# A change to a kernel

A Trainium2 kernel in Tile. Each change is traced through the code before it is run; then its result is given, and at the end why.

## The inputs

From the reference program:

~~~python
D_MODEL = 1024
BATCH = 1
SEQ = 512
DEPTH = 1
EPS = 1e-6
GLA_HEADS = 4
GLA_HDK = 48
GLA_HDV = 96
GLA_DK = GLA_HEADS * GLA_HDK
GLA_DV = GLA_HEADS * GLA_HDV
GLA_LR = 16
GLA_TAU = 16.0
GLA_CHUNK = 64
SB_HEADS = 6
SB_HD = 64
SB_W = SB_HEADS * SB_HD
SB_BLOCK = 128
POOL_WINDOWS = (2, 4, 8, 16)
POOL_GROUPS = 4
POOL_GC = 64
POOL_W = POOL_GROUPS * POOL_GC
POOL_MAX = 16
D_MIX = GLA_DV + SB_W + POOL_W
PROJ_SIZES = (GLA_DK, GLA_DK, GLA_DV, GLA_DV, GLA_LR, SB_W, SB_W, SB_W, POOL_W)
D_PROJ = GLA_DK * 2 + GLA_DV * 2 + GLA_LR + SB_W * 3 + POOL_W
MOE_GROUPS = 4
MOE_EPG = 8
N_EXPERTS = MOE_GROUPS * MOE_EPG
MOE_TOPK = 2
D_EXPERT = 256
PLE_DIM = 256
kernel_name = "hybrid_gla_stickbreak_pool_hmoe"
_drawn_inputs = setup_inputs
def setup_inputs(seed: int = 0) -> dict:
    key = jax.random.key(seed)
    ks = jax.random.split(key, 24)
    L, D = DEPTH, D_MODEL
    nrm = lambda k, shape, s: jax.random.normal(k, shape, jnp.float32) * s
    gain = lambda k, shape: 1.0 + 0.02 * jax.random.normal(k, shape, jnp.float32)
    return {
        "x": nrm(ks[0], (BATCH, SEQ, D), 1.0),
        "p": nrm(ks[1], (DEPTH, BATCH, SEQ, PLE_DIM), 1.0),
        "norm1_g": gain(ks[2], (L, D)),
        "w_in": nrm(ks[3], (L, D, D_PROJ), D ** -0.5),
        "gla_w_lr2": nrm(ks[4], (L, GLA_LR, GLA_DK), GLA_LR ** -0.5),
        "gla_b_lr": nrm(ks[5], (L, GLA_DK), 0.1),
        "gla_norm_g": gain(ks[6], (L, GLA_HDV)),
        "pool_w": nrm(ks[7], (L, POOL_GROUPS, POOL_GC, POOL_GC), POOL_GC ** -0.5),
        "pool_scale": gain(ks[8], (L, POOL_W)),
        "w_out": nrm(ks[9], (L, D_MIX, D), D_MIX ** -0.5),
        "norm2_g": gain(ks[10], (L, D)),
        "router_group_w": nrm(ks[11], (L, D, MOE_GROUPS), D ** -0.5),
        "router_group_b": nrm(ks[12], (L, MOE_GROUPS), 0.01),
        "router_exp_w": nrm(ks[13], (L, D, N_EXPERTS), D ** -0.5),
        "router_exp_b": nrm(ks[14], (L, N_EXPERTS), 0.01),
        "exp_w_gate": nrm(ks[15], (L, N_EXPERTS, D, D_EXPERT), D ** -0.5),
        "exp_w_up": nrm(ks[16], (L, N_EXPERTS, D, D_EXPERT), D ** -0.5),
        "exp_w_down": nrm(ks[17], (L, N_EXPERTS, D_EXPERT, D), D_EXPERT ** -0.5),
        "ple_norm_g": gain(ks[18], (L, D)),
        "ple_gate_w": nrm(ks[19], (L, D, D), D ** -0.5),
        "ple_gate_b": nrm(ks[20], (L, D), 0.01),
        "ple_proj_w": nrm(ks[21], (L, PLE_DIM, D), PLE_DIM ** -0.5),
        "final_norm_g": gain(ks[22], (D,)),
    }
def setup_inputs(seed=0):
    import zlib
    import numpy as np
    out = dict(_drawn_inputs(seed))
    spreads = {}
    factors = {'gla_norm_g': 14.157,
     'pool_scale': 11.63,
     'router_group_b': 8.0,
     'router_exp_b': 18.707,
     'ple_norm_g': 64.0,
     'ple_gate_b': 64.0,
     'final_norm_g': 8.01,
     'norm2_g': 4.388}
    for name, (base, spread) in spreads.items():
        noise = np.random.default_rng([zlib.crc32(name.encode()), seed]).standard_normal(out[name].shape)
        drawn = base * np.exp(spread * noise) if base else spread * noise
        out[name] = __import__('jax').numpy.asarray(drawn.astype(out[name].dtype))
    for name, factor in factors.items():
        out[name] = (out[name] * factor).astype(out[name].dtype)
    return out
~~~

## The kernel

This version passes the check below. Parts that the changes do not touch are left out, as marked.

~~~python
from contextlib import ExitStack, nullcontext
import concourse.bass as bass
import concourse.tile as tile
from concourse import mybir
from concourse._compat import with_exitstack
F32 = mybir.dt.float32
F32R = mybir.dt.float32r
BF = mybir.dt.bfloat16
I32 = mybir.dt.int32
U32 = mybir.dt.uint32
U8 = mybir.dt.uint8
AF = mybir.ActivationFunctionType
ALU = mybir.AluOpType
PSUM = bass.MemoryType.PSUM
P = 128
S = 512
D = 1024
NT = S // P
KC = D // P
EPS = 1e-6
NWP = 5
WO_EARLY = (4, 5, 6, 7)
WO_LATE = (3, 0, 1, 2)
ON_POOL = (0, 3, 7)
W_IN = (384, 400, 384, 384, 256, 384, 384)
FILL = (8, 3, 0, 1, 0, 1, 0, 1, 0, 1, 1, 1, 4, 2, 2, 2, 9)
# ... lines 27 to 32 stand in the diff
class Banks:
    USES = {"pj": (0, 1, 2), "z": (3, 4, 5, 6), "po": (7,),
            "pe": (0, 1, 2), "gu": (0, 1), "dn": (2, 3), "sc": (4, 5), "s4": (4, 5, 2, 3), "pg": (0, 1, 2, 3),
            "xt": (6,), "ht": (7,)}
    def __init__(self, pool):
        self.pool, self.n = pool, {}
    def __call__(self, name, use):
        i = self.n[use] = self.n.get(use, -1) + 1
        banks = self.USES[use]
        return self.pool.tile([P, 512], F32, name=name, tag=f"b{banks[i % len(banks)]}")
def rsqrt_cols(nc, pool, ms, n, tag, K):
    r = pool.tile([P, n], F32, name=tag, tag=tag, bufs=2)
    nc.gpsimd.tensor_tensor(r, ms, K["mhalf"][:, :n], ALU.pow)
    return r
def split(nc, h, l, src):
    nc.scalar.activation(h, src, AF.Copy)
    nc.vector.tensor_tensor(l, src, h.bitcast(F32), ALU.subtract)
def out_proj(nc, K, mixh, mixl, hf, t, ks):
    p = K["ps"]("po", "pj")
    n = 0
    ts_, hs = slice(t * P, (t + 1) * P), slice(hf * 512, hf * 512 + 512)
    for i, k in enumerate(ks):
        for a, b in ((mixh, 0), (mixh, 1), (mixl, 0)):
            nc.tensor.matmul(p, a[k][:, ts_], K["wo"][k][:, b, hs], start=(n == 0), stop=(n == 3 * len(ks) - 1))
            n += 1
        if i < len(ks) - 1:
            yield
    y = K["h1"][t][:, hs]
    nc.vector.tensor_tensor(y, y, p, ALU.add)
    yield
def mixers(ctx, tc, A, K, dbg):
    nc = tc.nc
    V, SC, PE, G = nc.vector, nc.scalar, nc.tensor, nc.gpsimd
    ident, mix, ps = K["ident"], K["mix"], K["ps"]
    sv = mix.tile([P, NT, 512], F32, name="sv", tag="m0")[:, :, :384]
    chunk = {}
    for i, js in ((3, (2, 3)), (1, (4, 5)), (2, (6, 7))):
        m = mix.tile([P, len(js), 2, S], F32R, name="mx", tag=f"m{i}")
        for n, j in enumerate(js):
# ... lines 72 to 75 left out
    pp = pctx.enter_context(tc.tile_pool(name="proj", bufs=1, side="left"))
    gectx = ExitStack()
    ge = gectx.enter_context(tc.tile_pool(name="ge", bufs=1, side="right"))
    gqT = ge.tile([P, 2, S], F32, name="gqT")
    gkT = ge.tile([P, 2, S], F32, name="gkT")
# ... lines 81 to 93 left out
    sb = sbctx.enter_context(tc.tile_pool(name="sb", bufs=1, side="right"))
    half = lambda name: sb.tile([P, 16 + S], F32, name=name, tag="half", bufs=4)
    sqk = {}
    skl = K["eu"].tile([P, 3, S], F32R, name="skl", tag="u7")
# ... lines 98 to 101 left out
    def pj():
        return ps("pj", "pj")
    def pz():
        return ps("z", "z")
    xh = [pp.tile([P, S], F32R, name=f"xh{i}") for i in range(KC)]
    xl = [pp.tile([P, S], F32R, name=f"xl{i}") for i in range(KC)]
# ... lines 108 to 117 stand in the diff
                split(nc, w[:, 0], w[:, 1], raw)
                wp.append(w)
    def piece(j, k):
        load_w(4 * j + k // 2 + NWP)
        w = wp[4 * j + k // 2]
        return w[:, 0, k % 2], w[:, 1, k % 2]
    xr = []
    for k in range(KC):
        tag, n = ("half", 4) if k < 7 else ("a", 2)
        xr.append(e_tile() if k < 3 else sb.tile([P, S], F32, name="xr", tag=tag, bufs=n))
        ld = nc.sync.dma_start(xr[k], A["xT"][k])
        if k % 2 == 0:
            load_w(k // 2 + 1)
        SC.activation(xh[k], xr[k], AF.Copy, scale=g1[:, k:k + 1])
        V.scalar_tensor_tensor(xl[k], xr[k], g1[:, k:k + 1], xh[k].bitcast(F32), ALU.mult, ALU.subtract)
    for k in range(KC):
        SC.activation(xr[k], xr[k], AF.Square)
        if k > 1:
            (G if k % 2 else V).tensor_tensor(xr[k % 2], xr[k % 2], xr[k], ALU.add)
    V.tensor_tensor(xr[0], xr[0], xr[1], ALU.add)
    with tc.issue_after(ld.ins):
        nc.sync.dma_start(ident, A["ident"])
        tri = sb.tile([P, 1280], F32, name="tri", tag="tl", bufs=2)[:, :256]
        nc.sync.dma_start(tri, A["triangles"])
        nc.sync.dma_start(mask, A["mask"])
        nc.sync.dma_start(wlr2, A["w_lr2"])
        nc.sync.dma_start(wpool, A["pool_w"])
        nc.sync.dma_start(pcol, A["pool_cols"])
        nc.sync.dma_start(pcorr, A["pool_corr"])
        nc.sync.dma_start(gng, bcast(A["gla_g"]))
    onec = pp.tile([P, 1], F32, name="onec")
    V.memset(onec, 1.0)
    ms = pp.tile([P, NT], F32, name="ms")
# ... lines 151 to 158 stand in the diff
    def rms_cols():
        pm = ps("pm", "po")
        for t in range(NT):
            PE.matmul(pm[:, t:t + 1], xr[0][:, t * P:(t + 1) * P], onec, start=True, stop=True)
        V.tensor_scalar(ms, pm[:, :NT], 1.0 / D, EPS, ALU.mult, ALU.add)
        G.tensor_tensor(rs, ms, K["mhalf"][:, :NT], ALU.pow)
    def rms_row():
        pr = ps("pr", "po")
        for t in range(NT):
            PE.transpose(pr[:, t * P:(t + 1) * P], rs[:, t:t + 1].to_broadcast([P, P]), ident)
        SC.activation(R, pr, AF.Copy)
    def proj_T(j, blocks, at={}):
        p = [pj() for _ in blocks]
        n = 0
        for k in range(KC):
            at.get(k, int)()
            wh, wl = piece(j, k)
            for a, b in ((wh, xh), (wh, xl), (wl, xh)):
                for (i, _, _), q in zip(blocks, p):
                    PE.matmul(q, a[:, i * P:(i + 1) * P], b[k], start=(n == 0), stop=(n == 3 * KC - 1))
                n += 1
        def rest():
            for (_, out, scale), q in zip(blocks, p):
                if isinstance(out, list):
                    for i, o in enumerate(out):
                        V.tensor_tensor(o, q[64 * i:64 * i + 64], R[64 * i:64 * i + 64], ALU.mult)
                elif scale is None:
                    V.tensor_tensor(out, q, R, ALU.mult)
                else:
                    V.scalar_tensor_tensor(out, q, scale, R, ALU.mult, ALU.mult)
        return rest
    def proj_tok(j, out, at={}, lr=None):
        p = [pz() if j == 1 else pj() for _ in range(3)] + [ps("po", "po") if j == 6 else pz()]
        n = 0
        for k in range(KC):
            at.get(k, int)()
            wh, wl = piece(j, k)
            for a, b in ((xh, wh), (xh, wl), (xl, wh)):
                for t in range(NT):
                    PE.matmul(p[t][:, :W_IN[j]], a[k][:, t * P:(t + 1) * P], b, start=(n == 0), stop=(n == 3 * KC - 1))
                n += 1
        for t in range(NT):
            SC.activation(out[:, t, :], p[t][:, :384], AF.Copy, scale=rs[:, t:t + 1])
            if lr is not None:
                SC.activation(lr[:, t, :16], p[t][:, 384:400], AF.Copy, scale=rs[:, t:t + 1])
    off = {2: 0, 3: 256, 1: 384, 0: 768}
    def sb_head(h, out):
        c, i0 = h // 2, h % 2
        own = slice(64 * i0, 64 * i0 + 64)
        q, kk, kl = sqk[c][:, i0], sqk[c][:, 2 + i0], skl[own, c]
        th = sb.tile([P, 1280], F32R, name="th", tag="th", bufs=2)
        tl = sb.tile([P, 1280], F32R, name="tl", tag="tl", bufs=2)
        a = out[i0] = sb.tile([P, 1280], F32, name="a", tag="a", bufs=2)
# ... lines 212 to 215 left out
        for blocks in ((2, 3), (1,), (0,)):
            z = ps("z", "z")
# ... lines 218 to 270 left out
    def pool_mix(c, u):
# ... lines 272 to 274 left out
        for i, d in enumerate(steps):
            nxt = w[i % 2]
            lo = 64 if i == len(steps) - 1 else 0
# ... lines 278 to 287 left out
        SC.activation(y, p, AF.Copy, scale=pcol[:, 2 + c:3 + c])
# ... lines 289 to 291 left out
        SC.activation(tmp, tmp, AF.Exp, scale=-1.0)
        SC.activation(tmp, tmp, AF.Ln, bias=1.0)
# ... lines 294 to 306 left out
    def qk(j, *which, at={}):
        src = [half("sq")[:, :S] for _ in which]
        out = proj_T(j, [(i, x, 0.125 if kind == "q" else None) for x, (i, kind, c) in zip(src, which)], at)
        def rest():
            out()
            for x, (i, kind, c) in zip(src, which):
                if c not in sqk:
                    sqk[c] = K["eu"].tile([P, 4, S], F32R, name="sqk", tag=f"u{4 + c}")
                for e in range(2):
                    own, other = slice(64 * e, 64 * e + 64), slice(64 - 64 * e, 128 - 64 * e)
                    if kind == "q":
                        q = sqk[c][:, e]
                        SC.activation(q[own], x[own], AF.Copy)
                        V.tensor_tensor(q[other], x[own], q[own].bitcast(F32), ALU.subtract)
                    else:
                        k = sqk[c][:, 2 + e]
                        SC.activation(k[own], x[own], AF.Copy)
                        SC.activation(k[other], x[own], AF.Copy)
                        V.tensor_tensor(skl[own, c], x[own], k[own].bitcast(F32), ALU.subtract)
        return rest
    with tc.manual_schedule(engines={mybir.EngineType.PE}):
        warm(9)
        rest = qk(0, (0, "q", 0), (1, "k", 0), (2, "q", 1), at={7: rms_cols})
# ... lines 330 to 361 left out
        for hf in range(2):
# ... lines 363 to 368 left out
    hp = ctx.enter_context(tc.tile_pool(name="hp", bufs=1, side="left"))
    h1 = K["h1"] = [hp.tile([P, D], F32, name=f"h1_{t}") for t in range(NT)]
# ... lines 371 to 374 left out
        for _ in range(n):
# ... lines 376 to 395 left out
    pe.enter_context(tc.manual_schedule(engines={mybir.EngineType.PE}))
# ... lines 397 to 434 left out
    for n in range(7):
# ... lines 436 to 441 left out
        for c in range(2):
            if n == 0:
                V.tensor_copy(ST[:, c, 0], p[:, c, :96])
            else:
                V.scalar_tensor_tensor(ST[:, c, n], ST[:, c, n - 1], E1[:, c, n * 64 + 63:n * 64 + 64], p[:, c, :96],
                                       ALU.mult, ALU.add)
        fill(FILL[2 + n])
    def heads(t):
        p = pz()
        for h in range(4):
            for par in range(2):
                r = slice(64 * par, 64 * par + 64)
                PE.matmul(p[r, 96 * h:96 * h + 96], att[h][r, t], gv[r, t, 96 * h:96 * h + 96],
                          start=(h == 0), stop=False, skip_group_check=True)
        for h in range(4):
            for par in range(2):
                n, c, i = 2 * t + par, h // 2, h % 2
                if n == 0:
                    continue
                PE.matmul(p[64 * par:64 * par + 64, 96 * h:96 * h + 96], gq2[i][:, c, n * 64:n * 64 + 64], ST[:, c, n - 1],
                          start=False, stop=False, skip_group_check=True)
        SC.activation(o[:, t, :], p[:, :384], AF.Copy)
        for h in range(4):
            SC.activation(spf[:, (h % 2) * 96:(h % 2) * 96 + 96], p[:, 96 * h:96 * h + 96], AF.Square, accum_out=oms[:, t, h:h + 1])
        V.tensor_scalar(oms[:, t], oms[:, t], 1.0 / 96, EPS, ALU.mult, ALU.add)
        ors = rsqrt_cols(nc, gl, oms[:, t], 4, "ors", K)
        V.tensor_tensor(hv(o[:, t]), hv(o[:, t]), ors[:, :, None].to_broadcast([P, 4, 96]), ALU.mult)
        V.tensor_tensor(o[:, t], gs[:, t], o[:, t], ALU.mult)
    def finish(t):
        p = ps("pt", "z")
        for c in range(3):
            PE.transpose(p[:, c * P:(c + 1) * P], o[:, t, c * P:(c + 1) * P], ident)
        pv = p[:, :384].rearrange("p (c n) -> p c n", c=3)
        ts_ = slice(t * P, (t + 1) * P)
        SC.activation(m[:, :, 0, ts_], pv[:, :2], AF.Copy)
        SC.activation(mixh[2][:, ts_], pv[:, 2], AF.Copy)
        V.tensor_tensor(m[:, :, 1, ts_], pv[:, :2], m[:, :, 0, ts_].bitcast(F32), ALU.subtract)
        V.tensor_tensor(mixl[2][:, ts_], pv[:, 2], mixh[2][:, ts_].bitcast(F32), ALU.subtract)
# ... lines 480 to 482 left out
    m = mix.tile([P, 2, 2, S], F32R, name="mx", tag="m0")
    for j in range(2):
        mixh[j], mixl[j] = m[:, j, 0], m[:, j, 1]
    for t in range(NT):
        finish(t)
        fill(FILL[13 + t])
    pe.close()
    if dbg:
        for i in range(8):
            dbg(f"mixh{i}", mixh[i].bitcast(F32))
            dbg(f"mixl{i}", mixl[i].bitcast(F32))
# ... lines 494 to 496 left out
def body(tc, A, out, dbg=None, stage=9):
    nc = tc.nc
    G = nc.gpsimd
    with ExitStack() as ctx:
        K = {}
        per = ctx.enter_context(tc.tile_pool(name="per", bufs=1, side="left"))
        K["mix"] = ctx.enter_context(tc.tile_pool(name="mix", bufs=1, side="right"))
        K["ident"] = per.tile([P, P], F32, name="ident")
        K["mhalf"] = per.tile([P, 16], F32, name="mhalf")
        G.memset(K["mhalf"], -0.5)
# ... lines 507 to 512 stand in the diff
def ffn(ctx, tc, A, K, mixh, mixl, out, dbg, stage):
    nc = tc.nc
# ... lines 515 to 521 stand in the diff
    ur = ctx.enter_context(tc.tile_pool(name="ur", bufs=1, side="right"))
    h1 = K["h1"]
    ring = [(ul, f"u{i}") for i in range(3, NL)] + [(K["eu"], f"u{k}") for k in WO_EARLY]
    ring += [(ul, "u2")] + [(ur, f"u{i}") for i in range(NR)]
    raw_slots = ring[NL - 4], (ul, "u2")
    wo_slots = [(ul, "u0"), (ul, "u1"), (mix, "m1"), (mix, "m2")]
    ring += wo_slots[:2]
    slot_of = {}
    def unit(dt, shape, slot=None):
        slot = slot or ring.pop(0)
        u = slot[0].tile(shape, dt, name="unit", tag=slot[1])
        slot_of[id(u)] = slot, u
        return u
    def free(*us):
        ring.extend(slot_of[id(u)][0] for u in us)
    def big(n, dt=F32, shape=(P, D)):
        return mw.tile(list(shape), dt, name="big", tag=f"big{n}")
    def xt_half(hf, dt=F32):
        return mw.tile([P, 4, P], dt, name="xT", tag=f"xT{hf}")
    order = ExitStack()
    order.enter_context(tc.manual_schedule(engines={mybir.EngineType.SP}))
    g2c = cw.tile([P, KC], F32, name="g2c")
    rw = cw.tile([P, KC, 36], F32, name="rw", tag="rw")
    rb = mw.tile([P, 36], F32, name="rb")
    cm = cw.tile([P, 3, P], BF, name="cm")
    io = cw.tile([P, 104], F32, name="io")
# ... lines 548 to 554 stand in the diff
        raws = [unit(F32, [P, 2, D], slot) for slot in raw_slots]
        for i, k in enumerate(WO_LATE):
            raw = raws[i // 2][:, i % 2]
            nc.sync.dma_start(raw, A["w_out"][k])
            wo[k] = unit(F32R, [P, 2, D], wo_slots[i])
            SC.activation(wo[k][:, 0], raw, AF.Copy)
            (V if i >= 2 else G).tensor_tensor(wo[k][:, 1], raw, wo[k][:, 0].bitcast(F32), ALU.subtract)
    def part(hf, t, ks):
        for _ in out_proj(nc, K, mixh, mixl, hf, t, ks):
            pass
    slab, loads = {}, []
    def load_units(m=96):
        while ring and m and len(slab) < 96:
            n, m = len(slab), m - 1
            n = n - n % 6 + (0, 3, 1, 4, 2, 5)[n % 6]
            slab[n] = unit(F32, [P, 2048])
            loads.append(nc.sync.dma_start(slab[n], A["w_exp"][n // 3, n % 3]).ins)
# ... lines 572 to 576 left out
    nc.sync.dma_start(g2c, A["norm2_c"])
    nc.sync.dma_start(rw, A["router_w"])
    nc.sync.dma_start(cmf, A["count_m"])
    nc.sync.dma_start(io, A["iotas"])
    nc.sync.dma_start(g3c, A["ple_norm_c"])
    load_units(3)
    nc.sync.dma_start(rb, bcast(A["router_b"]))
    load_units(2)
    pT = big(0)
    nc.sync.dma_start(pT, A["pT"])
    pW = unit(F32, [P, 2, D])
    nc.sync.dma_start(pW, A["ple_proj_w"])
    eo = [mix.tile([P, 2, D], F32, name="eo", tag=m) for m in ("m2", "m1")]
    def ple_steps():
        for j in range(8):
            t, hf = j // 2, j % 2
            p = ps("pe", "pe")
            for k in range(2):
                PE.matmul(p, pT[:, k * S + t * P:k * S + (t + 1) * P], pW[:, k, hf * 512:hf * 512 + 512], start=(k == 0), stop=(k == 1))
                if k:
                    e = SC.activation(eo[t // 2][:, t % 2, hf * 512:hf * 512 + 512], p, AF.Copy)
                yield e if k else None
    ple_left = ple_steps()
    def ple(n):
        return [next(ple_left) for _ in range(n)][-1]
    V.tensor_copy(cm.rearrange("p a b -> p (a b)"), cmf)
# ... lines 603 to 609 stand in the diff
    gp = mw.tile([P, NT, 8], F32, name="gp")
    V.memset(gp, -3.0e38)
    def small(name, n, dt=F32, bufs=2):
        return mw.tile([P, n], dt, name=name, tag=name, bufs=bufs)
    def zt(name):
        return ps(name, "z")
    rt_in = {}
    xg = []
    def route_in(t, hf):
        if hf == 0:
            rt_in[t] = small("ms2", 2), {}, ps("pl", "po")
        ms2, hT, pl = rt_in[t]
        hs = slice(hf * 512, hf * 512 + 512)
        p = zt("xt")
        for k in range(4):
            PE.transpose(p[:, k * P:(k + 1) * P], h1[t][:, (4 * hf + k) * P:(4 * hf + k + 1) * P], ident)
        hT[hf] = xt_half(hf)
        SC.activation(hT[hf].rearrange("p k n -> p (k n)"), p, AF.Copy)
        junk = mw.tile([P, 512], BF, name="junk", tag="hidT")
        SC.activation(junk, h1[t][:, hs], AF.Square, accum_out=ms2[:, hf:hf + 1])
    def logits(t, hf):
        ms2, hT, pl = rt_in[t]
        for k in range(4 * hf, 4 * hf + 4):
            PE.matmul(pl[:, :36], hT[hf][:, k % 4], rw[:, k], start=(k == 0), stop=(k == KC - 1))
    def route(t):
        (ms2, hT, pl), ms = rt_in[t], small("ms", 1)
        V.tensor_tensor(ms, ms2[:, 0:1], ms2[:, 1:2], ALU.add)
        V.tensor_scalar(ms, ms, 1.0 / D, EPS, ALU.mult, ALU.add)
        r = rsqrt_cols(nc, mw, ms, 1, "rs2", K)
        tn = xg[1] if t == NT - 1 else big(1)
        SC.activation(tn, h1[t], AF.Copy, scale=r)
        nc.sync.dma_start(tnd[t * P:(t + 1) * P, :], tn)
        yield
        lg = small("lg", 32)
        V.scalar_tensor_tensor(gp[:, t, :4], pl[:, :4], r, rb[:, :4], ALU.mult, ALU.add)
        V.scalar_tensor_tensor(lg, pl[:, 4:36], r, rb[:, 4:], ALU.mult, ALU.add)
        yield
        g8, gi = small("g8", 8, bufs=3), small("gi", 8, U32)
# ... lines 648 to 651 left out
        gf, oh = small("gf", 1), small("oh4", 4)
        V.tensor_copy(gf, gi[:, 0:1])
        yield
        V.tensor_scalar(oh, iota32[:, :4], gf, None, ALU.is_equal)
        V.tensor_scalar(gf, gf, 8.0, None, ALU.mult)
        yield
        pr, ein = small("pr", 32), small("ein", 8)
        V.tensor_tensor(pr.rearrange("p (g e) -> p g e", g=4), lg.rearrange("p (g e) -> p g e", g=4),
                        oh[:, :, None].to_broadcast([P, 4, 8]), ALU.mult)
        yield
        V.tensor_reduce(ein, pr.rearrange("p (g e) -> p e g", g=4), AX, ALU.add)
        yield
        e8, ei = small("e8", 8, bufs=3), small("ei", 8, U32)
# ... lines 665 to 668 left out
        id2 = small("id2", 2, bufs=3)
        V.tensor_scalar(id2, ei[:, 0:2], gf, None, ALU.add)
        yield
        c0 = small("c0", 32, bufs=3)
        V.tensor_scalar(c0, iota32, id2[:, 0:1], None, ALU.is_equal)
        yield
        V.scalar_tensor_tensor(Ab[:, t], iota32, id2[:, 1:2], c0, ALU.is_equal, ALU.add)
        chosen[t] = g8, e8, id2, c0
    def position(t):
# ... lines 678 to 681 left out
        V.scalar_tensor_tensor(posA[:, t], Ab[:, t], -1024.0, pp[:, :32], ALU.mult, ALU.add)
    def weights(t, g8, e8, id2, c0):
        few = small("few", 8, bufs=3)
        ngm, d, ed, gsum = (few[:, i:i + 1] for i in range(4))
        ge = few[:, 4:]
        V.tensor_scalar(ngm, g8[:, 0:1], -1.0, None, ALU.mult)
        V.tensor_tensor(d, e8[:, 1:2], e8[:, 0:1], ALU.subtract)
        SC.activation(ge, gp[:, t, :4], AF.Exp, bias=ngm, accum_out=gsum)
        SC.activation(ed, d, AF.Exp)
        yield
        wk, den = small("wk", 2), small("den", 1)
# ... lines 693 to 698 stand in the diff
        rt = lambda i: Rt[:, t, :, 2 * i:2 * i + 2]
        pe = lambda a: a.rearrange("p (i e) -> p i e", e=2)
        V.tensor_copy(rt(0), pe(cw))
        V.tensor_tensor(pe(c0), pe(cw), rt(0), ALU.subtract)
        V.tensor_copy(rt(1), pe(c0))
# ... lines 704 to 706 left out
    def run(steps, n=99):
        for _ in range(n):
# ... lines 709 to 711 left out
    with tc.manual_schedule(engines={mybir.EngineType.PE}):
        for hf in range(2):
# ... lines 714 to 728 left out
        ring.append((mix, "m3"))
        logits(*halves[-3])
        route_in(*halves[-1])
    if dbg:
        for t in range(NT):
            dbg(f"h1{t}", h1[t])
        dbg("posA", posA.rearrange("p t e -> p (t e)"))
# ... lines 736 to 744 stand in the diff
    xTs = {}
    def slot_sums(i, c0, c1):
        p = ps("sl", "ht")
        for t in range(NT):
            PE.matmul(p[:, c0:c1], Dm[i][:, t].rearrange("p e s -> p (e s)"), Rt[:, t, i, c0:c1], start=(t == 0), stop=(t == NT - 1))
        V.tensor_copy(SL[:, i % 4, c0:c1], p[:, c0:c1])
    def one_hot(i, t):
        if t == 0:
            Dm[i] = mw.tile([P, NT, 2, 64], BF, name="Dm", tag="Dm")
# ... lines 754 to 760 stand in the diff
                             bounds_check=S - 1, oob_is_err=False)
    def slots_of(i):
        for t in range(NT):
            one_hot(i, t)
# ... lines 765 to 774 stand in the diff
        for k in range(4):
            PE.transpose(p[:, k * P:(k + 1) * P], xg[i % 2][:, (4 * hf + k) * P:(4 * hf + k + 1) * P], ident)
        V.tensor_tensor(xTs[i, hf], p.rearrange("p (a b) -> p a b", a=4),
                        g2c[:, 4 * hf:4 * hf + 4, None].to_broadcast([P, 4, P]), ALU.mult)
    hid_, out_, DTs = {}, {}, {}
    def gate_up(i, between):
        w = [[slab[6 * i + 3 * e + j] for j in range(3)] for e in range(2)]
        gu = ps("gu", "gu")
        for k in range(KC):
            for e in range(2):
                PE.matmul(gu[64 * e:64 * e + 64], xTs[i, k // 4][:, k % 4, 64 * e:64 * e + 64], w[e][k // 4][:, 512 * (k % 4):512 * (k % 4) + 512],
                          start=(k == 0), stop=(k == KC - 1))
            if k < KC - 1:
                between(k)
        sg, hid = mw.tile([P, 256], F32, name="sg", tag="hidT"), cw.tile([P, 256], F32, name="hid", tag="rw")
        SC.activation(sg, gu[:, :256], AF.Silu)
        V.scalar_tensor_tensor(hid, sg, wsl[:, i:i + 1], gu[:, 256:], ALU.mult, ALU.mult)
        hid_[i] = w, hid
        between(KC - 1)
    def onehot_T(i):
# ... lines 795 to 813 stand in the diff
                for e in range(2):
# ... lines 815 to 843 stand in the diff
        if k in ON_POOL:
            G.tensor_tensor(raw, raw, g.to_broadcast([P, D]), ALU.mult)
            G.tensor_tensor(w[:, 1], raw, w[:, 0].bitcast(F32), ALU.subtract)
        else:
            V.scalar_tensor_tensor(w[:, 1], raw, g, w[:, 0].bitcast(F32), ALU.mult, ALU.subtract)
    order.enter_context(tc.manual_schedule(engines={mybir.EngineType.PE}))
    with tc.manual_schedule(engines={mybir.EngineType.DVE}):
# ... lines 851 to 872 left out
        G.memset(xg[1], 0.0)
# ... lines 874 to 883 left out
    for hf in range(2):
        gather_T(0, hf)
    done = ple(1)
    with tc.issue_after(done.ins):
        SC.preload_act_table_set("silu_and_others")
    free(pW)
    hold = dram.tile([1, 1], I32, name="hold")
    nc.sync.dma_start(hold, idx[:1, 1:2])
# ... lines 892 to 941 stand in the diff
            V.tensor_scalar(ms, m, 1.0 / D, EPS, ALU.mult, ALU.add)
        else:
            V.scalar_tensor_tensor(ms, m, 1.0 / D, ms, ALU.mult, ALU.add)
        return ms
# ... lines 946 to 952 stand in the diff
        hs = slice(hf * 512, hf * 512 + 512)
        SC.activation(hT[t][:, 0, hs], p, AF.Copy)
        return lambda: V.tensor_tensor(hT[t][:, 1, hs], p, hT[t][:, 0, hs].bitcast(F32), ALU.subtract)
    def rms(t):
        m2 = small("pm", 2)
        for hf in range(2):
            SC.activation(junk[:, hf], h1[t][:, hf * 512:hf * 512 + 512], AF.Square, accum_out=m2[:, hf:hf + 1])
        ms = mean_sq(mean_sq(None, m2[:, 0:1]), m2[:, 1:2])
        rh[t] = rsqrt_cols(nc, mw, ms, 1, "rsp", K)
    def prep(t):
        for hf in range(2):
            turn(t, hf)()
        rms(t)
    def gate(t, p, k, hs, ab, start, stop):
        ks = slice(k * P, k * P + P)
        for n, (a, b) in enumerate(ab):
            PE.matmul(p, hT[t][:, a, ks], gw[k][:, b, hs], start=start and n == 0, stop=stop and n == len(ab) - 1)
    def finish(t, pieces, first=lambda j, p, hs: None):
        m, ms, ot = small("lm", 4), None, big(t % 2)
        h3 = [h3s[:, 2 * (t % 2) + hf] for hf in range(2)]
        for j, (hf, c, n, p) in enumerate(pieces):
            hs = slice(hf * 512 + c, hf * 512 + c + n)
            first(j, p, hs)
            g = h3[hf][:, c:c + n]
            V.scalar_tensor_tensor(g, p, rh[t], rows[:, 0, hs], ALU.mult, ALU.add)
            SC.activation(g, g, AF.Sigmoid)
            V.tensor_tensor(g, g, eo[t // 2][:, t % 2, hs], ALU.mult)
            V.tensor_tensor(g, g, h1[t][:, hs], ALU.add)
            SC.activation(junk[:, hf, c:c + n], g, AF.Square, accum_out=m[:, j:j + 1])
            V.tensor_tensor(ot[:, hs], g, rows[:, 1, hs], ALU.mult)
            ms = mean_sq(ms, m[:, j:j + 1])
        r = rsqrt_cols(nc, mw, ms, 1, "rsl", K)
        SC.activation(ot[:, :512], ot[:, :512], AF.Copy, scale=r)
        nc.scalar.dma_start(out[t * P:(t + 1) * P, :512], ot[:, :512])
        V.tensor_scalar(ot[:, 512:], ot[:, 512:], r, None, ALU.mult)
        nc.sync.dma_start(out[t * P:(t + 1) * P, 512:], ot[:, 512:])
    def last(t, at={}):
        def products(j, p, hs):
            for k in range(KC):
                at.get((j, k), int)()
# ... lines 993 to 1067 stand in the diff
    V.scalar_tensor_tensor(cws, posA, CAP - 1024.0, cws, ALU.is_ge, ALU.mult)
    om, on = mw.tile([P, 1], BF, name="om"), mw.tile([1, 1], I32, name="on")
    omx = small("omx", 1)
    V.tensor_reduce(omx, cws, mybir.AxisListType.XY, ALU.max)
    V.tensor_scalar(om, omx, 0.0, None, ALU.is_gt)
    po = ps("pov", "xt")
# ... lines 1074 to 1076 left out
    def overflow():
        ocd = dram.tile([32, P, NT], F32, name="ocd")
        for t in range(NT):
            nc.sync.dma_start(ocd.rearrange("e p t -> p e t")[:, :, t], cws[:, t])
        with tc.For_i(0, 32, 1) as e:
            w = [unit(F32, [P, 2048], ov_slots[j]) for j in range(3)]
            for j in range(3):
                nc.sync.dma_start(w[j], A["w_exp"][bass.ds(e, 1), j].rearrange("o p n -> (o p) n"))
            oc = mw.tile([P, NT], F32, name="oc")
            nc.sync.dma_start(oc, ocd[bass.ds(e, 1)].rearrange("o p n -> (o p) n"))
            for t in range(NT):
                xr = big(0)
                nc.sync.dma_start(xr, tnd[t * P:(t + 1) * P, :])
                xT = [xt_half(hf) for hf in range(2)]
                for hf in range(2):
                    p = ps("xt", "xt")
# ... lines 1093 to 1096 left out
                gu = ps("gu", "gu")
                for k in range(KC):
                    PE.matmul(gu, xT[k // 4][:, k % 4], w[k // 4][:, 512 * (k % 4):512 * (k % 4) + 512], start=(k == 0), stop=(k == KC - 1))
                sg, hid = mw.tile([P, 256], F32, name="sg", tag="hidT"), cw.tile([P, 256], F32, name="hid", tag="rw")
                SC.activation(sg, gu[:, :256], AF.Silu)
                V.scalar_tensor_tensor(hid, sg, oc[:, t:t + 1], gu[:, 256:], ALU.mult, ALU.mult)
                pT = ps("ht", "ht")[:, :256].rearrange("p (f n) -> p f n", f=2)
                hT = mw.tile([P, 2, P], F32, name="hidT", tag="hidT")
                for f in range(2):
                    PE.transpose(pT[:, f], hid[:, f * P:(f + 1) * P], ident)
                SC.activation(hT, pT, AF.Copy)
                for hf in range(2):
                    dn = ps("dn", "dn")
                    for f in range(2):
                        PE.matmul(dn, hT[:, f], w[2][:, 1024 * f + 512 * hf:1024 * f + 512 * hf + 512],
                                  start=(f == 0), stop=(f == 1))
                    y = h1[t][:, 512 * hf:512 * hf + 512]
# ... lines 1114 to 1121 stand in the diff
    g = {k: np.asarray(v) for k, v in inp.items()}
    d = {}
    x = g["x"].reshape(S, D)
    d["x"] = x
    d["xT"] = np.ascontiguousarray(x.T.reshape(KC, P, S))
    cols = lambda v: np.ascontiguousarray(v.reshape(-1, P).T)
# ... lines 1128 to 1131 left out
    for s in sizes:
        parts.append(w[:, off:off + s])
# ... lines 1134 to 1143 left out
    d["w_in"] = np.zeros((7, P, KC, 400), f)
    for j, c in enumerate(chunks):
        d["w_in"][j, :, :, :W_IN[j]] = np.concatenate(c, 1).reshape(KC, P, W_IN[j]).transpose(1, 0, 2)
    wl = np.zeros((4, 32, 256), f)
# ... lines 1148 to 1150 left out
    wp = np.zeros((P, 2, P), f)
    for i in range(4):
        r = slice(64 * (i % 2), 64 * (i % 2) + 64)
        wp[r, i // 2, r] = g["pool_w"][0, i]
    d["pool_w"] = wp
# ... lines 1156 to 1163 left out
    same = (i[:, None] // 64) == (i[None, :] // 64)
# ... lines 1165 to 1167 left out
    d["w_out"] = g["w_out"][0].reshape(KC, P, D)
    d["norm2_c"] = cols(g["norm2_g"])
    rw = np.concatenate([g["router_group_w"][0], g["router_exp_w"][0]], 1)
    d["router_w"] = np.ascontiguousarray(rw.reshape(KC, P, 36).transpose(1, 0, 2))
# ... lines 1172 to 1176 left out
    io = np.zeros((P, 104), f)
# ... lines 1178 to 1199 left out
def kernel(**inputs):
# ... lines 1201 to 1205 left out
    arrays, A = {}, {}
    for n, a in packed.items():
        a = np.ascontiguousarray(a)
        arrays[f"in_{n}_dram"] = a
        A[n] = nc.dram_tensor(f"in_{n}_dram", a.shape, mybir.dt.from_np(a.dtype), kind="ExternalInput").ap()
# ... lines 1211 to 1215 left out
~~~

## The check

Each version is built for the chip and then run in the instruction-level simulator with its race detector on. The run must end, and the outputs must be finite and agree with the reference within bounds. A version can fail by a data race, a semaphore race, a deadlock, NaN or inf, wrong values, a read of memory that it has not written, or a refusal by the build. The simulator fills memory that was never written with NaN and refuses most reads of bytes that still belong to an earlier tile. Tile gives a tile its slot at its first write; tiles of one tag take their slots in the order in which the code first writes them, while other ready work may be reordered; a deadlock over slots is found when the kernel is built.

## Change 1, to the kernel above

~~~diff
--- before.py
+++ after.py
@@ -27,6 +27,7 @@
 PLE = (2, 1, 2, 3, 1, 2)
 AHEAD = 3
 NR, NL = 4, 9
+CLEAR = (9, 10, 11, 12)
 CAP = 64
 def bcast(ap, parts=P):
     return bass.AP(tensor=ap.tensor, offset=ap.offset, ap=[[0, parts]] + [list(a) for a in ap.ap])
@@ -108,10 +109,15 @@
     g1 = pp.tile([P, KC], F32, name="g1")
     nc.scalar.dma_start(g1, A["norm1_g"])
     wp = []
+    zeros = K["eu"].tile([P, 2048], F32, name="zero", tag="u6")
+    G.memset(zeros[:, 256:], 0.0)
     def load_w(upto):
         with tc.high_priority() if len(wp) > 3 else nullcontext():
             while len(wp) < min(upto, 28):
                 j, k0 = len(wp) // 4, 2 * (len(wp) % 4)
+                if len(wp) in CLEAR:
+                    n = 256 * CLEAR.index(len(wp))
+                    nc.sync.dma_start(K["yd"][n:n + 256, :].rearrange("(p a) n -> p (a n)", a=2), zeros)
                 raw = pp.tile([P, 2, 400], F32, name="wraw", tag="wraw", bufs=3)[:, :, :W_IN[j]]
                 nc.sync.dma_start(raw, A["w_in"][j][:, k0:k0 + 2, :W_IN[j]])
                 w = pp.tile([P, 2, 2, 400], F32R, name="wp", tag="wp", bufs=NWP)[:, :, :, :W_IN[j]]
@@ -151,8 +157,8 @@
     rs = pp.tile([P, NT], F32, name="rs")
     R = pp.tile([P, S], F32, name="R")
     def warm(n):
-        z = K["eu"].tile([P, 512], BF, name="zero", tag="u6")
-        V.memset(z, 0.0)
+        V.memset(zeros[:, :256], 0.0)
+        z = zeros.bitcast(BF)[:, :512]
         p = pj()
         for _ in range(n):
             PE.matmul(p, z[:, :P], z, start=True, stop=True)
@@ -507,6 +513,8 @@
         K["eu"] = ctx.enter_context(tc.tile_pool(name="eu", bufs=1, side="left"))
         K["ps"] = Banks(ctx.enter_context(tc.tile_pool(name="ps", bufs=1, space=PSUM)))
         nc.scalar.preload_act_table_set("natural_log_exp_and_others")
+        K["dram"] = ctx.enter_context(tc.tile_pool(name="dram", bufs=1, space=bass.MemoryType.DRAM))
+        K["yd"] = K["dram"].tile([2 * S, D], F32, name="yd")
         mixh, mixl = mixers(ctx, tc, A, K, dbg)
         if stage >= 1:
             ffn(ctx, tc, A, K, mixh, mixl, out, dbg, stage)
@@ -515,7 +523,7 @@
     V, SC, PE, G = nc.vector, nc.scalar, nc.tensor, nc.gpsimd
     AX = mybir.AxisListType.X
     ident, mix = K["ident"], K["mix"]
-    dram = ctx.enter_context(tc.tile_pool(name="dram", bufs=1, space=bass.MemoryType.DRAM))
+    dram, yd = K["dram"], K["yd"]
     ul = ctx.enter_context(tc.tile_pool(name="ul", bufs=1, side="left"))
     cw = ctx.enter_context(tc.tile_pool(name="cw", bufs=1, side="left"))
     mw = ctx.enter_context(tc.tile_pool(name="mw", bufs=1, side="left"))
@@ -548,7 +556,7 @@
     g3c = cw.tile([P, KC], F32, name="g3c")
     stri, ones, identb = cm[:, 0], cm[:, 1], cm[:, 2]
     iota32, iota64 = io[:, 0:32], io[:, 32:96]
-    cmf = cw.tile([P, 384], F32, name="cmf", tag="cmf")
+    cmf = cw.tile([P, 448], F32, name="cmf", tag="cmf")[:, :384]
     ps = K["ps"]
     wo = K["wo"]
     def load_wo():
@@ -603,7 +611,7 @@
     V.tensor_tensor(rw, rw, g2c[:, :, None].to_broadcast([P, KC, 36]), ALU.mult)
     tnd = dram.tile([S, D], F32, name="tnd")
     Ab = mw.tile([P, NT, 32], BF, name="Ab")
-    pr_ = cw.tile([P, 384], F32, name="pr", tag="cmf")
+    pr_ = cw.tile([P, 448], F32, name="pr", tag="cmf")
     posA = pr_[:, :128].rearrange("p (t e) -> p t e", t=NT)
     Rt = pr_[:, 128:].bitcast(BF).rearrange("p (t i c) -> p t i c", t=NT, i=16)
     V.tensor_copy(Rt[:, :, :, 6:8], io[:, 96:104].rearrange("p (t o c) -> p t o c", t=NT, o=1).to_broadcast([P, NT, 16, 2]))
@@ -693,6 +701,7 @@
         V.scalar_tensor_tensor(den, ed, 1.0, gsum, ALU.add, ALU.mult)
         V.reciprocal(wk[:, 0:1], den)
         V.tensor_tensor(wk[:, 1:2], ed, wk[:, 0:1], ALU.mult)
+        V.tensor_scalar(Rt[:, t, :, 8:10], iota32.rearrange("p (i e) -> p i e", e=2), id2[:, 1:2], float(S), ALU.is_equal, ALU.mult)
         c1 = cw = small("c1", 32)
         V.tensor_scalar(c1, iota32, id2[:, 1:2], wk[:, 1:2], ALU.is_equal, ALU.mult)
         V.scalar_tensor_tensor(cw, c0, wk[:, 0:1], c1, ALU.mult, ALU.add)
@@ -736,9 +745,10 @@
     if stage < 2:
         return
     Dm = {}
-    SL = mw.tile([P, 4, 8], F32, name="SL")
+    SL = mw.tile([P, 4, 10], F32, name="SL")
     wsl = mw.tile([P, 16], F32, name="wsl")
     idx = mw.tile([P, 16], I32, name="idx")
+    idy = mw.tile([P, 16], I32, name="idy")
     xg2 = mix.tile([P, 2, D], F32, name="xg", tag="m0")
     xg += [xg2[:, 0], xg2[:, 1]]
     G.memset(xg[0], 0.0)
@@ -754,7 +764,7 @@
         V.tensor_tensor(Dm[i][:, t], iota64[:, None, :].to_broadcast([P, 2, 64]),
                         posA[:, t, 2 * i:2 * i + 2, None].to_broadcast([P, 2, 64]), ALU.is_equal)
     def fetch(i):
-        slot_sums(i, 6 if i < 2 else 0, 8)
+        slot_sums(i, 6 if i < 2 else 0, 8 if i < 2 else 10)
         V.scalar_tensor_tensor(idx[:, i:i + 1], SL[:, i % 4, 6:7], 1024.0, SL[:, i % 4, 7:8], ALU.add, ALU.add)
         G.indirect_dma_start(out=xg[i % 2], out_offset=None, in_=tnd,
                              in_offset=bass.IndirectOffsetOnAxis(ap=idx[:, i:i + 1], axis=0),
@@ -765,10 +775,13 @@
         fetch(i)
     def slot_weights(i):
         if i < 2:
-            slot_sums(i, 0, 6)
+            slot_sums(i, 0, 10)
+        no = small("no", 1)
+        V.tensor_tensor(no, SL[:, i % 4, 6:7], SL[:, i % 4, 7:8], ALU.add)
         for e in range(2):
             r = slice(64 * e, 64 * e + 64)
             V.tensor_reduce(wsl[r, i:i + 1], SL[r, i % 4, :6].rearrange("p (c e) -> p e c", e=2)[:, e], AX, ALU.add)
+            V.scalar_tensor_tensor(idy[r, i:i + 1], SL[r, i % 4, 8 + e:9 + e], 1024.0, no[r], ALU.add, ALU.add)
     def gather_T(i, hf):
         xTs[i, hf] = xt_half(hf)
         p = ps("xt", "dn" if hf else "xt")
@@ -795,19 +808,18 @@
         pD = ps("pD", "xt").bitcast(BF)[:, :512].rearrange("p (t n) -> p t n", t=NT)
         for t in range(NT):
             PE.transpose(pD[:, t], Dm[i][:, t].rearrange("p e s -> p (e s)"), identb)
-        def rest():
-            DTs[i] = mw.tile([P, NT, P], F32R, name="DT", tag="DT") if i < 15 else xt_half(0, F32R)
-            SC.activation(DTs[i], pD, AF.Copy)
-        return rest
-    def down(i, between=lambda n: None):
+        DTs[i] = xt_half(0, F32R)
+        SC.activation(DTs[i], pD, AF.Copy)
+    def down(i):
         w, hid = hid_[i]
         pT = ps("ht", "ht")[:, :256].rearrange("p (f n) -> p f n", f=2)
         hT = mw.tile([P, 2, P], F32, name="hidT", tag="hidT")
         for f in range(2):
             PE.transpose(pT[:, f], hid[:, f * P:(f + 1) * P], ident)
         SC.activation(hT, pT, AF.Copy)
-        between(0)
         o = out_[i] = []
+        if i < 15:
+            o = big(i % 2)
         for hf in range(2):
             dn = ps("dn", "dn")
             for f in range(2):
@@ -815,29 +827,31 @@
                     PE.matmul(dn[64 * e:64 * e + 64], hT[:, f, 64 * e:64 * e + 64],
                               w[e][2][:, 1024 * f + 512 * hf:1024 * f + 512 * hf + 512],
                               start=(f == 0), stop=(f == 1))
+            if i < 15:
+                SC.activation(o[:, 512 * hf:512 * hf + 512], dn, AF.Copy)
+                continue
             o2 = big(hf, F32R, (P, 2, 512))
             oh, ol = o2[:, 0], o2[:, 1]
             SC.activation(oh, dn, AF.Copy)
-            if hf:
-                between(2)
             V.tensor_tensor(ol, dn, oh.bitcast(F32), ALU.subtract)
             o.append((oh, ol))
-            if not hf:
-                between(1)
-    def scatter(i, j, use="sc"):
-        DT, o, t, hf = DTs[i], out_[i], j // 2, j % 2
-        sc = ps("sc", use)
+        if i < 15:
+            G.indirect_dma_start(out=yd, out_offset=bass.IndirectOffsetOnAxis(ap=idy[:, i:i + 1], axis=0), in_=o, in_offset=None,
+                                 bounds_check=2 * S - 1, oob_is_err=False)
+    def scatter(j):
+        t, hf = j // 2, j % 2
+        sc = ps("sc", "sc")
         for q in range(2):
-            PE.matmul(sc, DT[:, t], o[hf][q], start=(q == 0), stop=(q == 1))
+            PE.matmul(sc, DTs[15][:, t], out_[15][hf][q], start=(q == 0), stop=(q == 1))
         y = h1[t][:, 512 * hf:512 * hf + 512]
-        return lambda: V.tensor_tensor(y, y, sc, ALU.add)
+        V.tensor_tensor(y, y, sc, ALU.add)
     gr, gw = [], {}
     def gate_load():
         for j in range(4):
             gr.append(unit(F32, [P, 2, D]))
             nc.sync.dma_start(gr[j], A["ple_gate_w"][:, 2 * j:2 * j + 2])
     def gate_hi(k):
-        w = gw[k] = unit(F32R, [P, 2, D], gw_slots[k])
+        w = gw[k] = unit(F32R, [P, 2, D])
         SC.activation(w[:, 0], gr[k // 2][:, k % 2], AF.Copy, scale=g3c[:, k:k + 1])
     def gate_lo(k):
         w, raw, g = gw[k], gr[k // 2][:, k % 2], g3c[:, k:k + 1]
@@ -892,50 +906,63 @@
     load_units()
     def between(i):
         def go(k):
-            if i > 0 and k in (3, 5, 7):
-                scatter(i - 1, k - 3)()
-                scatter(i - 1, k - 2)()
             if k == (0 if i else 3) and i + 2 < 16:
                 slots_of(i + 2)
-            if k == 4:
+            if k == 4 and i < 2:
                 for t in range(NT):
                     one_hot(i, t)
             if k == (2 if i > 1 else 6):
                 slot_weights(i)
             if k == 5 and i + 1 < 16:
                 gather_T(i + 1, 0)
+            if i == 14 and k == 3:
+                split_gate(0, 1)
+            if i == 15 and k == 3:
+                split_gate(2, 3)
+            if i == 15 and k == 5:
+                onehot_T(i)
+                split_gate(4, 5)
         return go
-    def behind(i):
-        rest = []
-        def go(n):
-            if n == 0:
-                rest.append(onehot_T(i))
-            if n < 2 and i > 0:
-                scatter(i - 1, 6 + n)()
-            if n == (0 if i == 15 else 1):
-                rest[0]()
-        return go
+    ys = []
+    def split_gate(*ks):
+        for k in ks:
+            gate_hi(k)
+            gate_lo(k)
+        free(gr[ks[0] // 2])
+    def add_y(t):
+        y = ys[t]
+        if t == 0:
+            V.tensor_tensor(h1[t], h1[t], y[:, 0], ALU.add)
+            V.tensor_tensor(h1[t], h1[t], y[:, 1], ALU.add)
+        else:
+            G.tensor_tensor(y[:, 0], y[:, 0], y[:, 1], ALU.add)
+            V.tensor_tensor(h1[t], h1[t], y[:, 0], ALU.add)
     ends = ExitStack()
     for i in range(16):
-        if i == 15:
+        if i == 14:
             ends.enter_context(tc.manual_schedule(engines={mybir.EngineType.Activation, mybir.EngineType.DVE}))
         gate_up(i, between(i))
         free(*(slab[6 * i + n] for n in (0, 3, 1, 4)))
+        if i == 12:
+            gate_load()
+        if i == 15:
+            split_gate(6, 7)
         load_units()
         if i < 15:
             gather_T(i + 1, 1)
-            down(i, behind(i))
+        down(i)
         free(slab[6 * i + 2], slab[6 * i + 5])
         load_units()
         if i == 14:
-            gate_load()
             rows = mix.tile([P, 2, D], F32, name="rows", tag="m0")
-            nc.sync.dma_start(rows[:, 0], bcast(A["ple_gate_b"]))
-            nc.sync.dma_start(rows[:, 1], bcast(A["final_norm_g"]))
-    ring += [slot_of[id(u)][0] for u in gr]
-    gw_slots, tT_slots, ov_slots = ring[:KC], ring[KC + 1:KC + 1 + NT], ring[KC + 1 + NT:KC + NT + 4]
-    junk = unit(F32, [P, 2, 512], ring[KC])
-    h3s = unit(F32, [P, 4, 512], ring[KC + NT + 4])
+            for t in range(NT):
+                ys.append(unit(F32, [P, 2, D]))
+                nc.sync.dma_start(ys[t], yd.rearrange("(r n) d -> n r d", r=2)[t * P:(t + 1) * P])
+                if t == 0:
+                    nc.sync.dma_start(rows[:, 0], bcast(A["ple_gate_b"]))
+                    nc.sync.dma_start(rows[:, 1], bcast(A["final_norm_g"]))
+    ov_slots = ring[:4]
+    junk, h3s = (unit(F32, shape, slot) for shape, slot in zip(([P, 2, 512], [P, 4, 512]), ring[4:]))
     def mean_sq(ms, m):
         if ms is None:
             ms = small("ms", 1)
@@ -946,7 +973,7 @@
     hT, rh = {}, {}
     def turn(t, hf):
         if hf == 0:
-            hT[t] = unit(F32R, [P, 2, D], tT_slots[t])
+            hT[t] = unit(F32R, [P, 2, D], slot_of[id(ys[t])][0])
         p = ps("xt", "xt" if hf else "ht")
         for k in range(4):
             PE.transpose(p[:, k * P:(k + 1) * P], h1[t][:, (4 * hf + k) * P:(4 * hf + k + 1) * P], ident)
@@ -993,75 +1020,20 @@
                 gate(t, p, k, hs, ((0, 0), (0, 1), (1, 0)), k == 0, k == KC - 1)
         pieces = [(0, 0, 512), (1, 0, 512)] if t < NT - 1 else [(0, 0, 512), (1, 0, 256), (1, 256, 256)]
         finish(t, [(hf, c, n, ps("pg", "pg")[:, :n]) for hf, c, n in pieces], products)
-    def tail(t0):
-        for t in range(t0, NT):
-            last(t, {(0, 4): lambda: prep(t + 1)} if t + 1 < NT else {})
-    def sums(*js):
-        for j in js:
-            scatter(15, j, "s4")()
-    def behind_hid(n):
-        behind(15)(n)
-        if n == 1:
-            gate_hi(0)
-            gate_lo(0)
-        if n == 2:
-            sums(0)
-    pg = [ps("pg", "pg") for _ in range(2)]
-    def gate_0(k, ab):
+    def tail(sums=lambda t: None):
+        sums(0)
+        prep(0)
+        for t in range(NT):
+            last(t, {(0, 1): lambda: sums(t + 1), (0, 5): lambda: prep(t + 1)} if t + 1 < NT else {})
+    def sums(t):
+        add_y(t)
         for hf in range(2):
-            gate(0, pg[hf], k, slice(hf * 512, hf * 512 + 512), ab, k == 0 and ab[0] == (0, 0), k == KC - 1 and ab[0] == (0, 1))
-    def early(*ks):
-        for k in ks:
-            gate_0(k, ((0, 0), (1, 0)))
-    down(15, behind_hid)
-    sums(2)
-    add = scatter(15, 4, "s4")
-    gate_hi(1)
-    lo = [turn(0, 0)]
-    sums(1)
-    lo[0]()
-    add()
-    sums(6, 3)
-    gate_hi(2)
-    lo.append(turn(0, 1))
-    early(0)
-    gate_lo(1)
-    lo[1]()
-    gate_hi(3)
-    gate_lo(3)
-    early(1)
-    sums(5)
-    gate_hi(4)
-    gate_lo(2)
-    early(2)
-    gate_lo(4)
-    early(3)
-    gate_hi(5)
-    sums(7)
-    gate_hi(6)
-    gate_lo(5)
-    early(4, 5)
-    gate_hi(7)
-    gate_lo(6)
-    gate_lo(7)
-    rms(0)
-    early(6)
-    lo = [turn(1, hf) for hf in range(2)]
-    early(7)
-    for f in lo:
-        f()
-    rms(1)
-    for k in range(KC):
-        gate_0(k, ((0, 1),))
+            scatter(2 * t + hf)
     SC.preload_act_table_set("sigmoid_and_others")
-    finish(0, [(hf, 0, 512, pg[hf]) for hf in range(2)])
+    tail(sums)
     ends.close()
-    if dbg:
-        for t in range(NT):
-            dbg(f"h2{t}", h1[t])
-    tail(1)
     order.close()
-    cws = mw.tile([P, NT, 32], F32, name="cws", tag="DT")
+    cws = mw.tile([P, NT, 32], F32, name="cws", tag="Dm")
     cwe = cws.rearrange("p t (i e) -> p t i e", e=2)
     V.tensor_tensor(cwe, Rt[:, :, :, 0:2], Rt[:, :, :, 2:4], ALU.add)
     V.tensor_tensor(cwe, cwe, Rt[:, :, :, 4:6], ALU.add)
@@ -1114,8 +1086,7 @@
                     V.tensor_tensor(y, y, dn, ALU.add)
     with tc.If(n_over > 0):
         overflow()
-        prep(0)
-        tail(0)
+        tail()
 def pack(inp):
     import numpy as np
     f = np.float32
~~~

### Trace

1. The hunks in order.
   - `CLEAR = (9, 10, 11, 12)`: indices of weight loads.
   - `zeros`, `eu` tag `u6`, [P, 2048] F32, with a Pool memset of columns 256 on. `load_w` gains four sync DMAs of it into `yd`.
   - `warm` uses the first 256 words of `zeros`, viewed as BF.
   - The DRAM pool moves to `body`, and `yd` [1024, 1024] is added.
   - `cmf` and `pr` grow from 384 to 448 words. `Rt` gets 10 columns, and `weights` writes columns 8:10.
   - `SL` is [P, 4, 10], `idy` is new, and `fetch` and `slot_weights` sum up to column 10.
   - `onehot_T` writes `xt_half(0)` at once. `down` for i < 15 writes one `big(i % 2)` and scatters it to `yd`. `scatter` serves pair 15 only.
   - `gate_hi` takes its unit from the ring. `gate_load` moves to i = 12, and `split_gate` runs at 14 and 15.
   - `ys` units are read back from `yd`; `add_y`, `hT` in the slot of `ys`, `junk`, `h3s` and `ov_slots` follow from the ring.
   - The hand-ordered tail is replaced by `tail(sums)`. `cws` moves to tag `Dm`.

2. Clearing `yd`. The four trips give n = 0, 256, 512, 768. Each slice is viewed as 128 by 2048, equal to `zeros`, so 1024 rows are covered. Load 12 is issued when 4j + k//2 + 5 > 12, at j = 2, k = 0. Does the next `u6` tile, `sqk[2]`, come earlier? `qk(0, ...)` makes only c = 0 and 1. j = 1 has width 400, the lr projection by `proj_tok`. So c = 2 cannot be written before the pieces of j = 2, provided `wp` is used in j order, which its five buffers need. The bodies of `e_tile` and any later `warm` call are left out. `warm(9)` writes words 0:256 and the Pool memset the rest before load 9, so every byte sent is written.

3. Indices. `Rt` has 448 - 128 = 320 words = 640 bf16 = 4·16·10. Column 8 + e holds 512 where the expert is the second choice, which is exact in bf16. `no` is columns 6 + 7, which `fetch` turns into the token by adding 1024. So `idy` is token + 512 for a second choice and 1024 for an empty slot; `bounds_check=2 * S - 1` is 1023, so empty slots are dropped. Two choices of one token use different rows. The DMA document of the Trainium skill asks for unique indices within one scatter, and the valid ones are unique. For e = 1 the operands all start at partition 64.

4. `slot_weights` for i < 2 sums columns 0..10 at k = 6, after `one_hot(i, t)` is rebuilt at k = 4. For i > 1 the sums come from `fetch(i)`, two pairs earlier. `SL[i % 4]` is overwritten by `fetch(i + 4)`, issued in pair i + 2. The values hold.

5. `onehot_T(15)` at k = 5 reads `Dm[15]`, built at i = 13; no `one_hot` follows. `DTs[15]` takes `xT0`, whose tile `xTs[15, 0]` is read for k = 0..3 only, already issued. `cws` needs 512 bytes and `Dm` has 1024. This closes.

6. Ring. 6 + 4 + 1 + 4 + 2 = 17, plus `m3` = 18 (`pW` is returned). Before `gate_up(12)` ends, 72 units are freed and 90 loaded. The four freed there go to `gr`. After `down(12)` 92 are loaded, in 13 all 96, and after `down(13)` the ring holds 2. At 14, k = 3, two go to `gw` and `gr[0]` comes back: 1. Then +4, +2, and four `ys`: 3. At 15: -2+1, -2+1, +4, -2+1, +2 = 6. `ring[:4]` and `ring[4:]` give 4 and 2, as the `zip` needs. This closes.

7. `ys` on the sync queue. The loads follow `down(14)` and wait on its scatter, whose slabs were loaded before. `hT[t]` takes the slot of `ys[t]` after `add_y(t)`, because `sums(t)` precedes `prep(t)`. This closes.

8. Tags `big0` and `big1`. `mw` has `bufs=1`, and `big` passes no `bufs`, so each tag has one slot. `down(15)` writes `o2 = big(hf, F32R, (P, 2, 512))`: hf 0 in `big0`, hf 1 in `big1`. Who reads them last? `scatter(j)` reads `out_[15][hf][q]` for j = 0..7, so the hf 0 tile is read by j = 0, 2, 4, 6, the last within `sums(3)`. The old code issued all eight `scatter(15, ...)` calls before its `finish(0, ...)`.

9. By hand through the new tail. `sums(0)` does j = 0, 1. `last(0)` calls `finish(0)`, where `ot = big(0)`. Is it only named there? Its first write is `V.tensor_tensor(ot[:, hs], g, rows[:, 1, hs], ALU.mult)` in the j = 0 piece. Before it, `products` runs `sums(1)`, j = 2, 3. `sums(2)` comes inside `last(1)` and `sums(3)` inside `last(2)`. So `ot` of t = 0 needs the `big0` slot while `o2` still has readers j = 4 and 6 to come.

10. Can those readers run first? DVE is under `manual_schedule` until `ends.close()`, so after the `ot` write it holds everything later, including the adds of `scatter(4)`. PE is also in order. It reaches `sums(2)` in `last(1)` at best; `prep(2)` then transposes `h1[2]`, which needs the adds of `add_y(2)` and `scatter(4)` on DVE, behind the blocked `ot` write. j = 6 lies later, in `last(2)`. PE waits for DVE, and DVE waits for the release of `o2`, which waits for PE's matmul of j = 6.

11. Could another slot or another order break the cycle? One slot per tag leaves no second buffer, and both engines are in hand order. With DVE free, `last(2)` would use `pg` banks 0 and 1 (0,1; 2,3; 0,1), and its tile in bank 0 would have to follow only the read of `p` in the t = 0 piece, which stands before the `ot` write. The fixed DVE order already closes the cycle, so this point is not needed.

12. Remaining places. The same clash exists for `big1` with `finish(1)`, since `sums(3)` comes in `last(2)`. In the overflow branch `tail()` has an empty `sums`, so it adds nothing there.

13. Ranking. The indices, the clear and the ring close. The slot cycle over `big0` between `o2` of pair 15 and `ot` of t = 0 holds on every schedule and is independent of data. Slot cycles are found at build time, so the expected first failure is a deadlock.

Verdict before the run: it deadlocks (chance of passing: 4 in 100).

### Result

The version deadlocked.

~~~text
DeadlockException: Deadlock detected!
Tile big_4066 (needed by I-4129, InstTensorTensor from kernel.py::1009) is waiting for a slot of tag 'big0' of pool 'mw' (bufs=1); all of that tag's slots are held by big_4016.
If the tiles on a line above must be live at the same time, raise bufs= for their tag or give some of them another tag.
  line 1183, in kernel: with tile.TileContext(nc, schedule_with_timeline_sim=True) as tc:
~~~

## Trying a fix

Steps 8 to 10 found this fault. In the message, `big_4066`, needed by I-4129 at line 1009, fits the `ot` of t = 0, and `big_4016` the `o2` of hf 0. A repair must place every reader of both `o2` tiles ahead of the first `ot` write; step 12's `big1` clash goes too.

~~~diff
--- before.py
+++ after.py
@@ -1025,5 +1025,8 @@
         prep(0)
         for t in range(NT):
-            last(t, {(0, 1): lambda: sums(t + 1), (0, 5): lambda: prep(t + 1)} if t + 1 < NT else {})
+            at = {(0, s): lambda s=s: sums(s) for s in range(1, NT)} if t == 0 else {}
+            if t + 1 < NT:
+                at[0, 5] = lambda: prep(t + 1)
+            last(t, at)
     def sums(t):
         add_y(t)
~~~

All of `sums(1)` to `sums(3)` now run at k = 1, 2, 3 of the first piece of `last(0)`, before its `ot` write, so `big0` and `big1` lose their last `o2` readers in time. The sums use banks 4 and 5, the gate bank 0, and every `prep` still follows its sums. All four `ys` must land earlier, but their loads need only pair 14. A fault that the build error hid, in indices or left-out lines, is the main risk. Chance of passing: 80 in 100.

The patched version passed the check.

The pass confirms that the slot cycle is gone for the check; the patched version was not run on a chip. The patch cures it, giving up the spread of `sums(2)` and `sums(3)` over later tiles. Some statements are too strong. "both `o2` tiles": `big1` only had a wait. "their loads need only pair 14": each reads `yd`, so it needs the scatters of pairs 0 to 14. The word "must" is also too strong: a different slot for `ot` would break the same cycle without moving the readers.

## Why change 1 failed

The deciding rule is one slot per tag with fixed engine order; it comes from the code and the message. A write that waits for the slot may not stand, on an engine in hand order, ahead of work that the slot's last reader needs.

The kernel before the change had the same `ot` line, but issued all eight `scatter(15, ...)` calls ahead of `finish(0, ...)`.

On a chip. The build stops while the instructions are being ordered, so no program exists and nothing reaches a chip.

The trace in hindsight. Steps 8 to 10 decided it and hold. Step 12 is false about `big1`: at the `ot` write of `finish(1)` only j = 7 still has to read the hf 1 tile, and `sums(3)` stands ahead of `prep(3)` in `last(2)`. The DVE work that PE needs to get there (`hT[2]`, the reads of banks 0, 4 and 5) comes before that write, so PE can reach j = 7 and free the slot; that is a wait, not a cycle. Recounted: the ring starts at 17, is 18 with `m3`, and ends at 6; `Rt` has 640 bf16; `yd` is cleared in four slices of 256 rows. Step 2 left open the bodies of `e_tile` and any later `warm` call, and step 3 takes the token encoding from left-out `io` values. The patched version, different only in where `sums(2)` and `sums(3)` are called, settles both doubts for the simulator. It also puts j = 7 ahead of every `ot` write, so it does not test the `big1` claim of step 12.

To carry over. When a change spreads the last readers of a single-slot tile across later steps, check every new tile of that tag written between those readers, on engines held in hand order. Here `ot` and `o2` shared `big0`.
